# Weight-scale computation regrouped: paired scales in the input projection, FFN first-block scales taken from the QKV sums pass, and related schedule shifts

A Trainium2 kernel in Tile, reviewed for correctness before it was run.

## The reference

~~~python
import math
import jax, jax.numpy as jnp
from jax import lax
import numpy as np
D_MODEL = 1024
BATCH = 1
SEQ = 1024
DEPTH = 2
GRID_W = 64
CTX_LEN = 256
N_EVEN = (DEPTH + 1) // 2
N_ODD = DEPTH // 2
D_FF = -(-8 * D_MODEL // (3 * 256)) * 256
RMS_EPS = 1e-6
FOURIER_CH = D_MODEL // 2
FOURIER_GROUPS = 4
FOURIER_GDIM = FOURIER_CH // FOURIER_GROUPS
HY_CH = D_MODEL - FOURIER_CH
HY_ORDER = 2
HY_SHORT = 3
HY_BANDS = 16
HY_EMB = 1 + 2 * HY_BANDS
HY_FILTER_HID = 64
HY_FAST_DECAY = 0.3
HY_SLOW_DECAY = 1.5
HY_DECAY_TARGET = 1e-2
AB_IN = FOURIER_CH + (HY_ORDER + 1) * HY_CH
NA_HEADS = 16
NA_HEAD_DIM = D_MODEL // NA_HEADS
NA_KH_MAX = 8
NA_KW = 16
NA_QCOLS = NA_KW
NA_KCOLS = 2 * NA_KW
kernel_name = "hybrid_fnet_hyena_natten_dit"
def rms_norm(x, g):
    x32 = x.astype(jnp.float32)
    y = x32 * lax.rsqrt(jnp.mean(x32 * x32, axis=-1, keepdims=True) + RMS_EPS)
    return (y * g.astype(jnp.float32)).astype(x.dtype)
def ada_mod(cond, w, b):
    m = (jax.nn.silu(cond) @ w + b)[..., None, :]
    return jnp.split(m, 6, axis=-1)
def modulate(h, shift, scale):
    return h * (1.0 + scale) + shift
def swiglu(u, w_gate, w_up, w_down):
    return (jax.nn.silu(u @ w_gate) * (u @ w_up)) @ w_down
def fourier_mix(p):
    B_, L, _ = p.shape
    g = p.astype(jnp.float32).reshape(B_, L, FOURIER_GROUPS, FOURIER_GDIM).transpose(0, 2, 1, 3)
    f = jnp.fft.fft2(g, norm="ortho").real
    return f.transpose(0, 2, 1, 3).reshape(B_, L, FOURIER_CH).astype(p.dtype)
def short_conv(u, w, b):
    K, C = w.shape
    pad = K // 2
    y = lax.conv_general_dilated(u, w[:, None, :].astype(u.dtype), (1,), [(pad, K - 1 - pad)],
                                 dimension_numbers=("NWC", "WIO", "NWC"), feature_group_count=C)
    return y + b.astype(u.dtype)
def hyena_filters(L, w1, b1, freq, w2, b2, w3):
    f32 = jnp.float32
    w1, b1, freq, w2, b2, w3 = (a.astype(f32) for a in (w1, b1, freq, w2, b2, w3))
    t01 = jnp.linspace(0.0, 1.0, L, dtype=f32)[:, None]
    bands = jnp.linspace(1e-4, HY_BANDS - 1, HY_BANDS, dtype=f32)[None, :]
    ang = (2.0 * math.pi / L) * jnp.arange(L, dtype=f32)[:, None] * bands
    z = jnp.concatenate([t01, jnp.cos(ang), -jnp.sin(ang)], axis=-1)
    h = jnp.sin(freq * (z @ w1 + b1))
    h = jnp.sin(freq * (h @ w2 + b2))
    h = (h @ w3).reshape(L, 2, HY_ORDER, HY_CH)
    max_decay = math.log(HY_DECAY_TARGET) / HY_FAST_DECAY
    min_decay = math.log(HY_DECAY_TARGET) / HY_SLOW_DECAY
    deltas = jnp.abs(jnp.linspace(min_decay, max_decay, HY_CH, dtype=f32))
    h = h * jnp.exp(-t01 * deltas)[:, None, None, :]
    h = h / jnp.sum(jnp.abs(h), axis=(0, 1), keepdims=True)
    fwd, bwd = h[:, 0], h[:, 1]
    return jnp.concatenate([fwd, jnp.zeros_like(fwd[:1]), bwd[:0:-1]], axis=0)
def long_conv(u, filt, skip):
    L = u.shape[1]
    uf = jnp.fft.rfft(u, n=2 * L, axis=1)
    ff = jnp.fft.rfft(filt, n=2 * L, axis=0)
    y = jnp.fft.irfft(uf * ff[None], n=2 * L, axis=1)[:, :L]
    return y + u * skip
def hyena_mix(p, conv_w, conv_b, w1, b1, freq, w2, b2, w3, skip):
    L = p.shape[1]
    z = short_conv(p, conv_w, conv_b).astype(jnp.float32)
    x1, x2, v = jnp.split(z, 3, axis=-1)
    filt = hyena_filters(L, w1, b1, freq, w2, b2, w3)
    skip = skip.astype(jnp.float32)
    v = x1 * long_conv(v, filt[:, 0], skip[0])
    v = x2 * long_conv(v, filt[:, 1], skip[1])
    return v.astype(p.dtype)
def mixer_ab(u, w_in, w_out, conv_w, conv_b, w1, b1, freq, w2, b2, w3, skip):
    p = u @ w_in
    y_f = fourier_mix(p[..., :FOURIER_CH])
    y_h = hyena_mix(p[..., FOURIER_CH:], conv_w, conv_b, w1, b1, freq, w2, b2, w3, skip)
    return jnp.concatenate([y_f, y_h], axis=-1) @ w_out
def dense_attention(q, k, v):
    s = jnp.einsum("bqhd,bkhd->bhqk", q, k).astype(jnp.float32) * (q.shape[-1] ** -0.5)
    p = jax.nn.softmax(s, axis=-1).astype(v.dtype)
    return jnp.einsum("bhqk,bkhd->bqhd", p, v)
def neighbourhood_attention(q, k, v, kc, vc, rpb):
    B_, L, H, dh = q.shape
    rows = L // GRID_W
    kh = min(NA_KH_MAX, rows)
    scale = dh ** -0.5
    n_chunk = GRID_W // NA_QCOLS
    qcol = np.arange(GRID_W).reshape(n_chunk, NA_QCOLS)
    kstart = np.clip(qcol[:, 0] - NA_KW // 2, 0, GRID_W - NA_KCOLS)
    kcol = kstart[:, None] + np.arange(NA_KCOLS)
    wstart = np.clip(qcol - NA_KW // 2, 0, GRID_W - NA_KW)
    col_ok = (kcol[:, None, :] >= wstart[:, :, None]) & (kcol[:, None, :] < wstart[:, :, None] + NA_KW)
    dc = np.clip(kcol[:, None, :] - qcol[:, :, None] + NA_KW - 1, 0, 2 * NA_KW - 2)
    qg = q.reshape(B_, rows, GRID_W, H, dh)
    kg = k.reshape(B_, rows, GRID_W, H, dh)
    vg = v.reshape(B_, rows, GRID_W, H, dh)
    n_loc = kh * NA_KCOLS
    def row_block(r):
        rs = jnp.clip(r - kh // 2, 0, rows - kh)
        q_r = lax.dynamic_index_in_dim(qg, r, axis=1, keepdims=False).reshape(B_, n_chunk, NA_QCOLS, H, dh)
        k_b = lax.dynamic_slice_in_dim(kg, rs, kh, axis=1)[:, :, kcol]
        v_b = lax.dynamic_slice_in_dim(vg, rs, kh, axis=1)[:, :, kcol]
        dr = rs + jnp.arange(kh) - r + (NA_KH_MAX - 1)
        bias = rpb[:, dr[None, None, :, None], dc[:, :, None, :]].astype(jnp.float32)
        s_loc = jnp.einsum("bcqhd,bicjhd->bhcqij", q_r, k_b).astype(jnp.float32) * scale + bias[None]
        s_loc = jnp.where(col_ok[:, :, None, :], s_loc, -jnp.inf)
        s_ctx = jnp.einsum("bcqhd,bjhd->bhcqj", q_r, kc).astype(jnp.float32) * scale
        s = jnp.concatenate([s_loc.reshape(B_, H, n_chunk, NA_QCOLS, n_loc), s_ctx], axis=-1)
        p = jax.nn.softmax(s, axis=-1).astype(v.dtype)
        p_loc = p[..., :n_loc].reshape(B_, H, n_chunk, NA_QCOLS, kh, NA_KCOLS)
        o = (jnp.einsum("bhcqij,bicjhd->bcqhd", p_loc, v_b)
             + jnp.einsum("bhcqj,bjhd->bcqhd", p[..., n_loc:], vc))
        return o.reshape(B_, GRID_W, H, dh)
    out = lax.map(row_block, jnp.arange(rows))
    return out.transpose(1, 0, 2, 3, 4).reshape(B_, L, H, dh)
def mixer_na(u_lat, u_ctx, w_qkv, w_out, rpb, with_ctx_out):
    B_, L, _ = u_lat.shape
    heads = lambda t: t.reshape(t.shape[0], t.shape[1], NA_HEADS, NA_HEAD_DIM)
    q, k, v = (heads(t) for t in jnp.split(u_lat @ w_qkv, 3, axis=-1))
    kc, vc = (heads(t) for t in jnp.split(u_ctx @ w_qkv[:, D_MODEL:], 2, axis=-1))
    y_lat = neighbourhood_attention(q, k, v, kc, vc, rpb).reshape(B_, L, D_MODEL) @ w_out
    if not with_ctx_out:
        return y_lat, None
    qc = heads(u_ctx @ w_qkv[:, :D_MODEL])
    y_ctx = dense_attention(qc, kc, vc).reshape(u_ctx.shape) @ w_out
    return y_lat, y_ctx
def setup_inputs(seed: int = 0) -> dict:
    key = jax.random.key(seed)
    ks = jax.random.split(key, 26)
    D = D_MODEL
    def nrm(k, shape, s):
        return jax.random.normal(k, shape, jnp.float32) * s
    return {
        "x": nrm(ks[0], (BATCH, SEQ, D), 1.0),
        "c": nrm(ks[1], (BATCH, D), 1.0),
        "ctx": nrm(ks[2], (BATCH, CTX_LEN, D), 1.0),
        "c_ctx": nrm(ks[3], (D,), 1.0),
        "ada_w": nrm(ks[4], (DEPTH, D, 6 * D), 0.5 * D ** -0.5),
        "ada_b": nrm(ks[5], (DEPTH, 6 * D), 0.02),
        "norm1_g": 1.0 + nrm(ks[6], (DEPTH, D), 0.02),
        "norm2_g": 1.0 + nrm(ks[7], (DEPTH, D), 0.02),
        "ffn_w_gate": nrm(ks[8], (DEPTH, D, D_FF), D ** -0.5),
        "ffn_w_up": nrm(ks[9], (DEPTH, D, D_FF), D ** -0.5),
        "ffn_w_down": nrm(ks[10], (DEPTH, D_FF, D), D_FF ** -0.5),
        "ab_w_in": nrm(ks[11], (N_EVEN, D, AB_IN), D ** -0.5),
        "ab_w_out": nrm(ks[12], (N_EVEN, FOURIER_CH + HY_CH, D), D ** -0.5),
        "hy_conv_w": nrm(ks[13], (N_EVEN, HY_SHORT, (HY_ORDER + 1) * HY_CH), HY_SHORT ** -0.5),
        "hy_conv_b": nrm(ks[14], (N_EVEN, (HY_ORDER + 1) * HY_CH), 0.02),
        "hy_f_w1": nrm(ks[15], (N_EVEN, HY_EMB, HY_FILTER_HID), HY_EMB ** -0.5),
        "hy_f_b1": nrm(ks[16], (N_EVEN, HY_FILTER_HID), 0.02),
        "hy_f_freq": 1.0 + nrm(ks[17], (N_EVEN, HY_FILTER_HID), 0.02),
        "hy_f_w2": nrm(ks[18], (N_EVEN, HY_FILTER_HID, HY_FILTER_HID), HY_FILTER_HID ** -0.5),
        "hy_f_b2": nrm(ks[19], (N_EVEN, HY_FILTER_HID), 0.02),
        "hy_f_w3": nrm(ks[20], (N_EVEN, HY_FILTER_HID, 2 * HY_ORDER * HY_CH), HY_FILTER_HID ** -0.5),
        "hy_bias": nrm(ks[21], (N_EVEN, HY_ORDER, HY_CH), 0.5),
        "na_w_qkv": nrm(ks[22], (N_ODD, D, 3 * D), D ** -0.5),
        "na_w_out": nrm(ks[23], (N_ODD, D, D), D ** -0.5),
        "na_rpb": nrm(ks[24], (N_ODD, NA_HEADS, 2 * NA_KH_MAX - 1, 2 * NA_KW - 1), 0.1),
        "final_g": 1.0 + nrm(ks[25], (D,), 0.02),
    }
def reference(x, c, ctx, c_ctx, ada_w, ada_b, norm1_g, norm2_g, ffn_w_gate, ffn_w_up, ffn_w_down,
              ab_w_in, ab_w_out, hy_conv_w, hy_conv_b, hy_f_w1, hy_f_b1, hy_f_freq, hy_f_w2, hy_f_b2,
              hy_f_w3, hy_bias, na_w_qkv, na_w_out, na_rpb, final_g):
    h_lat, h_ctx = x, ctx
    for i in range(DEPTH):
        last = i == DEPTH - 1
        even = i % 2 == 0
        j = i // 2
        need_ctx = (not last) or (not even)
        sh1, sc1, g1, sh2, sc2, g2 = ada_mod(c, ada_w[i], ada_b[i])
        u_lat = modulate(rms_norm(h_lat, norm1_g[i]), sh1, sc1)
        if need_ctx:
            csh1, csc1, cg1, csh2, csc2, cg2 = ada_mod(c_ctx, ada_w[i], ada_b[i])
            u_ctx = modulate(rms_norm(h_ctx, norm1_g[i]), csh1, csc1)
        if even:
            ab = (ab_w_in[j], ab_w_out[j], hy_conv_w[j], hy_conv_b[j], hy_f_w1[j], hy_f_b1[j],
                  hy_f_freq[j], hy_f_w2[j], hy_f_b2[j], hy_f_w3[j], hy_bias[j])
            y_lat = mixer_ab(u_lat, *ab)
            y_ctx = None if last else mixer_ab(u_ctx, *ab)
        else:
            y_lat, y_ctx = mixer_na(u_lat, u_ctx, na_w_qkv[j], na_w_out[j], na_rpb[j], not last)
        h_lat = h_lat + g1 * y_lat
        h_lat = h_lat + g2 * swiglu(modulate(rms_norm(h_lat, norm2_g[i]), sh2, sc2),
                                    ffn_w_gate[i], ffn_w_up[i], ffn_w_down[i])
        if not last:
            h_ctx = h_ctx + cg1 * y_ctx
            h_ctx = h_ctx + cg2 * swiglu(modulate(rms_norm(h_ctx, norm2_g[i]), csh2, csc2),
                                         ffn_w_gate[i], ffn_w_up[i], ffn_w_down[i])
    return rms_norm(h_lat, final_g)
_drawn_inputs = setup_inputs
def setup_inputs(seed=0):
    import zlib
    import numpy as np
    out = dict(_drawn_inputs(seed))
    spreads = {}
    factors = {'norm1_g': 8.0,
     'norm2_g': 6.653,
     'hy_conv_b': 8.0,
     'hy_f_w1': 3.333,
     'hy_f_b1': 8.0,
     'hy_f_freq': 8.0,
     'hy_f_w2': 2.947,
     'hy_f_b2': 8.0,
     'hy_f_w3': 3.165,
     'na_rpb': 8.0,
     'final_g': 2.813}
    for name, (base, spread) in spreads.items():
        noise = np.random.default_rng([zlib.crc32(name.encode()), seed]).standard_normal(out[name].shape)
        drawn = base * np.exp(spread * noise) if base else spread * noise
        out[name] = __import__('jax').numpy.asarray(drawn.astype(out[name].dtype))
    for name, factor in factors.items():
        out[name] = (out[name] * factor).astype(out[name].dtype)
    return out
~~~

## The kernel before

This version passed the check below.

Parts that the change does not touch are left out, as marked.

~~~python
import math
from contextlib import ExitStack, nullcontext
import numpy as np
import concourse.bass as bass
import concourse.tile as tile
from concourse import mybir
from concourse.masks import make_identity
F32 = mybir.dt.float32
F32R = mybir.dt.float32r
F16 = mybir.dt.float16
BF16 = mybir.dt.bfloat16
AF = mybir.ActivationFunctionType
ALU = mybir.AluOpType
AX = mybir.AxisListType.X
MUL, ADD, SUB, MAX, MIN = ALU.mult, ALU.add, ALU.subtract, ALU.max, ALU.min
P = 128
D = 1024
KB = D // P
LAT = 1024
CTX = 256
NFB = 22
HC = 512
NEG = -1.0e30
EPS = 1e-6
PCS = (2, 0, 1)
WID = {0: 512, 1: 512, 2: 256, 3: 256, 4: 256}
OFF = {0: 0, 1: 512, 3: 512, 4: 768}
KSTART = (0, 8, 24, 32)
PAD_C, PAD_T, SHIFT = 192, 160, 16
BOPS = ("B11", "B21", "T2", "T1", "T3", "B22", "T4")
def _f32(a):
    return np.ascontiguousarray(a, dtype=np.float32)
def _hi(x):
    u = _f32(x).view(np.uint32).astype(np.int64)
    return ((((u + 0x7FF + ((u >> 12) & 1)) >> 12) << 12).astype(np.uint32)).view(np.float32)
def _hilo(x64):
    h = _hi(_f32(x64))
    return h, _f32(x64 - h.astype(np.float64))
def _parts16(x64):
    h = x64.astype(np.float16)
    return h, (x64 - h.astype(np.float64)).astype(np.float16)
# ... lines 42 to 50 left out
def hyena_consts(L):
    f = np.float32
    H = L // 2
# ... lines 54 to 88 left out
    hw = 256 if H >= 256 else H
    inv = np.zeros((H // hw, 4, P, nb, 512), np.float16)
    for i, m in enumerate(vi):
        off = 0 if hw == 256 else (0, 128, 128, 0)[i]
        for j, part in enumerate(_parts16(m)):
            for h in range(H // hw):
                for fb in range(nb):
                    inv[h, i, :, fb, j * 256 + off:j * 256 + off + hw] = part[fb * P:(fb + 1) * P, h * hw:(h + 1) * hw]
    return dict(za=z[ia].T, zb=z[ib].T, wa=wa, wb=wb, ff=fwd(ff, False), vf=fwd(vf, True), vi=inv)
def fourier_consts(L):
    H = L // 2
# ... lines 100 to 162 left out
class Builder:
    def __init__(self, ctx, tc, a, out, taps=None, stop=None):
# ... lines 165 to 167 left out
        self.cp = ent(tc.tile_pool(name="cp", bufs=1))
        self.p4 = ent(tc.tile_pool(name="p4", bufs=20))
        self.p2 = ent(tc.tile_pool(name="p2", bufs=34))
        self.pg = ent(tc.tile_pool(name="pg", bufs=4))
        self.pt = ent(tc.tile_pool(name="pt", bufs=6))
        self.pko = ent(tc.tile_pool(name="pk", bufs=4))
        self.pw = ent(tc.tile_pool(name="pw", bufs=2))
        self.pp = ent(tc.tile_pool(name="pp", bufs=6, space=bass.MemoryType.PSUM))
        self.pq = ent(tc.tile_pool(name="pq", bufs=2, space=bass.MemoryType.PSUM))
        self.dr = ent(tc.tile_pool(name="dr", bufs=1, space=bass.MemoryType.DRAM))
        self.pad(self.cp, PAD_C)
        self.k = self.mk = self.pk = 0
        self.banks = 8
        self.sq, self.wsc, self.uslot = {}, {}, {}
    def pad(self, pool, w):
        self.nc.gpsimd.memset(pool.tile([P, w], F32, name="pad", tag="pad", bufs=1), 0.0)
    def follow(self, ins):
        return self.tc.issue_after(ins) if ins is not None else nullcontext()
    def nm(self, s):
        self.k += 1
        return f"{s}_{self.k}"
    def S4(self, dt=F32, w=1024):
        return self.p4.tile([P, w], dt, tag="s4", name=self.nm("s4"))
    def S2(self, dt=F32, w=512):
        return self.p2.tile([P, w], dt, tag="s2", name=self.nm("s2"))
    def G(self, dt=F32, w=512):
        return self.pg.tile([P, w], dt, tag="g", name=self.nm("g"))
    def T(self, dt=F32, w=512):
# ... lines 196 to 198 left out
        return self.pt.tile([P, w], dt, tag="t", name=self.nm("t"))
    def TK(self, dt=F32, w=512):
        return self.pko.tile([P, w], dt, tag="tk", name=self.nm("tk"))
    def PS(self):
        self.pk = (self.pk + 1) % self.banks
        return self.PQ() if self.pk >= 6 else self.pp.tile([P, 512], F32, tag="ps", name=self.nm("ps"))
    def PP(self):
        return self.pp.tile([P, 512], F32, tag="ps", name=self.nm("ps"))
    def PQ(self):
        return self.pq.tile([P, 512], F32, tag="pq", name=self.nm("pq"))
    def C(self, w, dt=F32, p=P):
        return self.cp.tile([p, w], dt, name=self.nm("c"), tag=self.nm("ct"))
    def DR(self, shape, dt=F32):
        return self.dr.tile(shape, dt, name=self.nm("d"), tag=self.nm("dt"))
    def ld(self, out, in_):
        self.last_ld = self.nc.sync.dma_start(out, in_).ins
    def lda(self, out, in_):
        self.nc.scalar.dma_start(out, in_)
    def ldr(self, out, in_):
        self.last_ldr = self.nc.gpsimd.dma_start(out, in_).ins
    def tap(self, name, ap):
# ... lines 220 to 230 left out
    def pair2(self, tags=("wh", "wl")):
        return [self.pw.tile([P, 1024], F32R, tag=g, name=self.nm(n)) for g, n in zip(tags, ("wh", "wl"))]
    def shifted(self, tag, name, w=1024):
        return self.pw.tile([P, 1056], F32R, tag=tag, name=self.nm(name))[:, SHIFT:SHIFT + w]
# ... lines 235 to 240 left out
    def weights(self, src, w=1024, cut=False, keep=None, wide=False, load=None):
        st = self.S4() if wide else self.pw.tile([P, 1024], F32, tag="ws", name=self.nm("ws"))
# ... lines 243 to 249 left out
    def mat(self, w, dt=F32R):
        self.mk ^= 1
        return self.pw.tile([P, w], dt, tag=("wh", "wl")[self.mk], name=self.nm("mat"))
    def cmat(self, w, src, view=None, small=False, shift=False):
# ... lines 254 to 258 left out
        st = self.pw.tile([P, w], F16, tag="ws", name=self.nm("cs"))
# ... lines 260 to 277 left out
    def new_act(self, pcs=PCS, wide=True, blocks=range(KB)):
# ... lines 279 to 295 left out
        return act
    def new_half(self, act, keys):
        w = WID[keys[0][1]]
        t = self.S4(F16, 2048) if w == 512 else self.S2(F16, 1024)
# ... lines 300 to 302 left out
    def weights16(self, src, scale, w=1024, cut=False, load=None):
        st = self.pw.tile([P, 1024], F32, tag="ws", name=self.nm("ws"))
        hi, lo = (self.pw.tile([P, 1024], F16, tag=g, name=self.nm(g)) for g in ("wh", "wl"))
# ... lines 306 to 365 left out
    def ada_group(self, l, m, conds, where):
        nc, a = self.nc, self.a
        for nb in range(m * 8, m * 8 + 8):
# ... lines 369 to 376 left out
            for c in reversed(conds):
# ... lines 378 to 382 left out
                half = self.pt.tile([P, 2], F32, tag="ah", name=self.nm("ah"))
# ... lines 384 to 408 left out
    def rms_begin(self, pc, accs=None, c0=0):
# ... lines 410 to 417 left out
        c = self.pt.tile([P, 16], F32, tag="st", name=self.nm("st"))
# ... lines 419 to 437 left out
    def norm_block(self, x, b, pc, l, m, act, r):
# ... lines 439 to 445 left out
        nc.vector.scalar_tensor_tensor(lo, t[:, :w], sh, hi.bitcast(F32), op0=ADD, op1=SUB)
    def norm_half(self, x, b, pc, act, r, cols):
        nc = self.nc
        w = WID[pc]
# ... lines 450 to 460 left out
    def filter_mlp(self):
# ... lines 462 to 497 left out
        self.sgn = self.S2(F32R)
        self.ldr(self.sgn, a["sgn"][:, :512])
        self.alt = self.C(4, F32R)
        self.ldr(self.alt, a["sgn"][:, 512:516])
        self.skip = self.C(8)
        self.ld(self.skip, a["skip"])
# ... lines 504 to 644 left out
    def short_conv(self, acc, hb, inv):
        nc = self.nc
        st = self.pt.tile([P, 16], F32, tag="st", name=self.nm("st"))
        nc.vector.tensor_scalar(st[:, 0:3], self.cw.rearrange("p (i h) -> p h i", h=12)[:, hb, 0:3], inv, None, op0=MUL)
        w0, w1, w2 = (st[:, i:i + 1] for i in range(3))
        bb = self.cw[:, 36 + hb:37 + hb]
        z = {}
        for pc in (0, 1, 2):
            w = WID[pc]
            t = self.S2()
            z[pc] = t
            nc.scalar.activation(t[:, :w], acc[pc][:, :w], AF.Identity, scale=w1, bias=bb)
            nc.vector.scalar_tensor_tensor(t[:, 1:w], acc[pc][:, 0:w - 1], w0, t[:, 1:w], op0=MUL, op1=ADD)
            nc.vector.scalar_tensor_tensor(t[:, 0:w - 1], acc[pc][:, 1:w], w2, t[:, 0:w - 1], op0=MUL, op1=ADD)
# ... lines 659 to 661 left out
    def in_proj(self, u, fill):
# ... lines 663 to 668 left out
        order = [0, 1, 2, 3, 4, 5, 6, 7, 8, 9, 12, 13, 14, 15, 10, 11]
        front = self.fourier_front()
        next(front)
        sums, cols = self.sums_of, self.wcol
        staged, scales, ready = {}, {}, {}
        def stage(k):
            if k < 16:
                staged[k] = self.S4()
                self.ld(staged[k], a["w_in"][order[k]])
                self.abs_sums([staged[k]], sums[:, k:k + 1])
        def scale(k):
            if k < 16:
                scales[k] = self.scale_cols(sums[:, k:k + 1], cols, 3 * k)
        def halves(k):
            if k < 16:
                t = [self.pw.tile([P, 1024], F16, tag=g, name=self.nm(g)) for g in ("wh", "wl")]
                self.half_split(staged.pop(k), scales[k][0], *t)
                ready[k] = t
        stage(0)
        scale(0)
        stage(1)
        scale(1)
        halves(0)
        for k, nb in enumerate(order):
            stage(k + 2)
            halves(k + 1)
            acc = self.lin(*ready.pop(k), 0, range(KB), u, PCS)
            scale(k + 2)
            inv = scales[k][1]
            for g, n in fill:
                for _ in range(n):
                    next(g, None)
            if nb < 4:
                self.p01 = [self.S2(), self.S2()]
                for pc in PCS:
                    t = self.S2(F32, 256) if pc == 2 else self.p01[pc]
                    w = WID[pc]
                    nc.scalar.mul(t[:, :w], acc[pc][:, :w], inv)
                    if pc == 2:
                        self.ld(self.pd[nb], t)
# ... lines 709 to 713 left out
            hb = nb - 4
            z = self.short_conv(acc, hb, inv)
            if hb < 8:
                for pc in PCS:
# ... lines 718 to 729 left out
    def hy_forward(self, sq, o):
        nc, a = self.nc, self.a
        PS, T = (self.PS, self.T) if sq == "l" else (self.PQ, self.T)
        nb = 4 if sq == "l" else 1
        H = nb * P
# ... lines 735 to 746 left out
        Y = self.Y[(sq, o)] = {}
        for cls in (0, 1):
            for fb in range(nb):
# ... lines 750 to 770 left out
                for kind, (x0, x1, op) in enumerate((((c, fr), (s, g), SUB), ((c, g), (s, fr2), ADD))):
# ... lines 772 to 775 left out
                    if nb == 4:
                        key = (kind, cls, fb // 2)
                        if key not in Y:
                            Y[key] = (self.S4(F32R), self.S4(F32R))
                        hi, lo = (q[:, (fb % 2) * 512:(fb % 2) * 512 + 512] for q in Y[key])
                    else:
                        hi, lo = self.S2(F32R), self.S2(F32R)
# ... lines 783 to 785 left out
    def hy_inverse(self, sq, o, y):
        nc, a = self.nc, self.a
        PS, T = (self.PS, self.T) if sq == "l" else (self.PQ, self.T)
        nb = 4 if sq == "l" else 1
        H = nb * P
        hw = 256 if sq == "l" else 128
        Y = self.Y[(sq, o)]
# ... lines 793 to 903 left out
    def fourier_load(self, sq):
        cg = self.S2(F32R)
        self.ldr(cg[:, :256], self.a["cg_" + sq][0])
        self.ldr(cg[:, 256:], self.a["cg_" + sq][1])
        cgf = self.S2(F32, P)
        self.ld(cgf, self.a["cgf_" + sq])
# ... lines 910 to 929 left out
    def fourier_send(self, prs, cg, g):
        c = 0
        for parts in self.channels(prs, cg, 4, self.PS):
            for t in parts:
                w = t.shape[1]
                self.ldr(self.fd[g][:, c:c + w], t.bitcast(F32))
                c += w
        yield
    def fourier_out(self, oe, oo, raw, H, T):
        nc = self.nc
        L = 2 * H
# ... lines 941 to 950 left out
    def fourier_l(self, y):
# ... lines 952 to 960 left out
        for i in (0, 1):
            for b in range(4):
                m = self.S4(F32R)
                self.ldr(m[:, :512], a["fc_l"][i, b, 0])
                self.ldr(m[:, 512:], a["fc_l"][i, b, 1])
                mats[(i, b)] = m
        load_ops(1)
# ... lines 968 to 998 left out
    def fourier_c(self, y):
# ... lines 1000 to 1002 left out
        for i in range(3):
            m = self.S2(F32R)
            self.ldr(m[:, :256], a["fc_c"][i, 0])
            self.ldr(m[:, 256:], a["fc_c"][i, 1])
            mats[i] = m
        raws = []
# ... lines 1009 to 1028 left out
    def out_proj(self, wname, y, groups, h, l, m, after, fill):
# ... lines 1030 to 1036 left out
        for pcs in groups:
# ... lines 1038 to 1047 left out
            after(pcs)
    def pair(self, key):
        if self.spare is None:
            t = self.S4(F16, 2048)
# ... lines 1052 to 1054 left out
        t = (t[:, :512], t[:, 512:1024])
        self.X[key] = t
        return t
    def half_split(self, src, scale, hi, lo):
        nc = self.nc
        nc.scalar.activation(hi, src, AF.Copy, scale=scale)
        nc.vector.scalar_tensor_tensor(lo, src, scale, hi, op0=MUL, op1=SUB)
    def operand_scale(self, l, m, conds):
        nc = self.nc
        if m not in self.uslot:
# ... lines 1065 to 1067 left out
        for c in conds:
# ... lines 1069 to 1073 left out
            nc.vector.scalar_tensor_tensor(b[:, c:c + 1], v[:, 2 * c + 1:2 * c + 2], 32.01, v[:, 2 * c:2 * c + 1],
                                           op0=MUL, op1=ADD)
        if len(conds) > 1:
            nc.vector.tensor_tensor(b[:, 0:1], b[:, 0:1], b[:, 1:2], MAX)
        nc.gpsimd.partition_all_reduce(v[:, 0:1], b[:, 0:1], channels=P, reduce_op=bass.bass_isa.ReduceOp.max)
        nc.vector.tensor_scalar(us[:, 1:2], v[:, 0:1], 1e-30, 1.0 / 8192.0, op0=MAX, op1=MUL)
        nc.vector.reciprocal(us[:, 0:1], us[:, 1:2])
        cols = {}
        for c in conds:
            t = cols[c] = slot[:, 12 + 16 * c:28 + 16 * c]
            nc.vector.tensor_scalar(t, self.ada[(l, c)][:, m * 8:m * 8 + 16], us[:, 0:1], None, op0=MUL)
        return cols, us[:, 1:2]
    def abs_sums(self, tiles, st):
        junk = self.T(BF16, 1024)
        for k, t in enumerate(tiles):
            self.nc.scalar.activation(junk[:, :t.shape[1]], t, AF.Abs, scale=2.0 ** -15, accum_out=st[:, k:k + 1])
    def qkv_sums(self):
        a = self.a
        self.qs = self.C(32)
        src = [a["wv"][ch, kp] for ch in range(2) for kp in range(4)]
        src += [a[n][b] for n in ("wq", "wk", "w_out2") for b in range(KB)]
        for k, x in enumerate(src):
            t = self.S4()
            self.ldr(t, x)
            self.abs_sums([t], self.qs[:, k:k + 1])
            if k % 2:
                yield
    def qkv_scales(self):
        nc = self.nc
        bounds = self.over_partitions(self.qs.rearrange("p (i k) -> p i k", k=1))
        t = self.C(8)
        nc.vector.tensor_reduce(t[:, :4], bounds.rearrange("p (i k) -> p i k", k=8), axis=AX, op=MAX)
        nc.vector.tensor_scalar(t[:, :4], t[:, :4], 1e-30, None, op0=MAX)
        nc.vector.reciprocal(t[:, 4:8], t[:, :4])
        self.u1col, usi = self.operand_scale(1, 0, (0, 1))
        c = self.C(3)
        nc.vector.tensor_scalar(c[:, 2:3], t[:, 1:2], usi, 0.125, op0=MUL, op1=MUL)
        nc.vector.tensor_scalar(c[:, 0:1], c[:, 2:3], t[:, 2:3], usi, op0=MUL, op1=MUL)
        nc.vector.tensor_scalar(c[:, 1:2], t[:, 0:1], t[:, 3:4], usi, op0=MUL, op1=MUL)
        self.wscale = {n: t[:, 4 + j:5 + j] for j, n in enumerate(("wv", "wq", "wk", "w_out2"))}
        self.qinv, self.oinv = c[:, 0:1], c[:, 1:2]
    def over_partitions(self, sums):
        st = self.pt.tile([P, 16], F32, tag="st", name=self.nm("st"))
        n = sums.shape[1]
        sb = st.bitcast(BF16)[:, :n]
        with self.nc.allow_low_precision(reason="a bound, within a factor of two"):
            self.nc.vector.tensor_reduce(sb, sums, axis=AX, op=ADD)
        ps = self.PS()
        self.mm(ps[:, :n], self.ones.bitcast(BF16)[:, 1::2], sb, True, True)
        return ps[:, :n]
    def weight_scale(self, tiles):
        st = self.pt.tile([P, 16], F32, tag="st", name=self.nm("st"))
        self.abs_sums(tiles, st)
        return self.scale_cols(st[:, :len(tiles)], self.wcol, 3 * len(self.wsc))
    def scale_cols(self, sums, cols, k):
        nc = self.nc
        ps = self.over_partitions(sums.rearrange("p (i k) -> p i k", i=1))
        s, b, inv = (cols[:, k + j:k + j + 1] for j in range(3))
        nc.vector.tensor_scalar(b, ps, 1e-30, None, op0=MAX)
        nc.vector.reciprocal(s, b)
        nc.vector.tensor_scalar(inv, b, self.usi, None, op0=MUL)
        return s, inv
    def wino_first(self, h, l, m, r):
        nc = self.nc
        self.X, self.raw, self.spare = {}, {}, None
        for j in range(4):
            for b in (j, j + 4):
                t = self.S2()
                sh, sc = self.ucol[0][:, b:b + 1], self.ucol[0][:, 8 + b:9 + b]
                nc.vector.scalar_tensor_tensor(t, h.ap(0, b, 0), sc, r, op0=MUL, op1=MUL)
                hi, lo = self.pair(("B11" if b < 4 else "B21", j))
# ... lines 1145 to 1148 left out
    def wino_second(self, h, l, m, r):
        nc = self.nc
        dsh = self.C(4)
        ad = self.ucol[0]
        nc.vector.tensor_tensor(dsh, ad[:, 4:8], ad[:, 0:4], SUB)
        def out(key, j, src):
            hi, lo = self.pair((key, j))
            nc.scalar.copy(hi, src)
            nc.vector.tensor_tensor(lo, src, hi, SUB)
# ... lines 1158 to 1194 left out
    def first_row(self, st, scale):
        t = [self.pw.tile([P, 1024], F16, tag=g, name=self.nm(g)) for g in ("wh", "wl")]
        self.half_split(st, scale, *t)
        wh, wl = t
        return {"A11": (wh[:, :512], wl[:, :512]), "A12": (wh[:, 512:], wl[:, 512:])}
    def wino_weights(self, key, done=None, half=None):
        nc = self.nc
        l, i, m = key
        w = self.a[("gate", "up")[m]]
        src = [w[l, 2 * i], w[l, 2 * i + 1]]
        st = []
# ... lines 1206 to 1211 left out
        else:
            st = [self.pw.tile([P, 1024], F32, tag="ws", name=self.nm("ws")), self.S4()]
            for t, x in zip(st, src):
                self.ld(t, x)
            a11, a12, a21, a22 = (t[:, c:c + 512] for t in st for c in (0, 512))
        if key not in self.wsc:
            self.wsc[key] = self.weight_scale(st)
        scale = self.wsc[key][0]
        yield
        w = self.first_row(st[0], scale) if done is None else done
        yield w
        def op(key, x):
            t = self.S2(F16, 1024)
            self.half_split(x, scale, t[:, :512], t[:, 512:])
            w[key] = (t[:, :512], t[:, 512:])
        s1, s2 = self.T(), self.T()
        nc.vector.tensor_tensor(s1, a21, a22, ADD)
# ... lines 1229 to 1275 left out
    def wino_begin(self, l, i, m, tile, ctile=None):
        key = (l, i, m)
        if key not in self.wsc:
            g = self.wino_weights(key)
            next(g)
            w = next(g)
        else:
            st = self.pw.tile([P, 1024], F32, tag="ws", name=self.nm("ws"))
            self.ld(st, self.a[("gate", "up")[m]][l, 2 * i])
            w = self.first_row(st, self.wsc[key][0])
        s = Steps(self.wino_steps(w, tile, ctile))
        s.w, s.whole = w, False
        s.to(2)
        return s
    def ffn(self, l, u, h, hs, second, after, keep=None, begun={}):
# ... lines 1291 to 1296 left out
        sums_of = self.sums_of
        def sums(i):
            w = a["down"][l]
            t = [self.S2() for _ in range(4)]
            a21, a22, a11, a12 = t
            with self.follow(self.last_ld):
                for x, (k, r) in zip(t, ((0, 1), (1, 1), (0, 0), (1, 0))):
                    self.ld(x, w[2 * i + k, r])
# ... lines 1305 to 1310 left out
            for k, x in (("S1", a22), ("S2", a11), ("S3", a21), ("S4", a12)):
                self.ldr(sops[i][k], x)
        todo = iter(())
        if l == 0:
            self.pad(self.pt, PAD_T)
        if u is not None:
            for fb in range(NFB):
                wide = 3 if fb < NFB - 2 else 2
                gh, gl = self.weights(a["gate"][l, fb], wide=wide)
                uh, ul = self.weights(a["up"][l, fb], wide=wide)
                lo = self.last_lo
                ga = self.lin(gh, gl, 0, range(KB), u, (2,))[2]
# ... lines 1323 to 1332 left out
            todo = (x for m in range(6) for x in self.ada_group(1, m, (0, 1) if m < 2 else (0,), "s4"))
        def finish(i, gate):
            up = self.res
            inv = self.wsc[(l, i, 1)][1]
# ... lines 1337 to 1421 left out
    def down(self, l, scales, bops, sops, hidc, hs, h, todo, after, keep):
# ... lines 1423 to 1524 left out
        if l == 0:
# ... lines 1526 to 1529 left out
            for kb in range(NFB):
# ... lines 1531 to 1538 left out
                f = self.pw.tile([P, 1024], F32, tag="ws", name=self.nm("ws")) if kb % 3 < 2 else self.S4()
# ... lines 1540 to 1593 left out
    def attn_prep(self, pr, u):
# ... lines 1595 to 1607 left out
        def value(c):
# ... lines 1609 to 1618 left out
            t = self.S2(F16, 1024)
            nc.scalar.activation(t[:, :w], st[:, :w], AF.Copy, scale=self.vs)
            nc.vector.scalar_tensor_tensor(t[:, w:2 * w], st[:, :w], self.vs, t[:, :w], op0=MUL, op1=SUB)
            vt.append(t)
# ... lines 1623 to 1626 left out
        for pc in (0, 1, 2):
            for i, s in enumerate(lin(*wk, pc, acc)):
                if i == 3:
                    value(len(vt))
                if pc == 1 and i == 6:
                    wq = self.weights16(a["wq"][pr], self.wscale["wq"])
# ... lines 1633 to 1640 left out
        for pc in (0, 1):
            for i, s in enumerate(lin(*wq, pc, acc, by_chunk)):
                if i == 3:
                    value(len(vt))
                if pc == 1 and i == 3 and pr < 7:
                    nxt = self.weights16(a["wk"][pr + 1], self.wscale["wk"])
                yield s
            for hd in (0, 1):
# ... lines 1649 to 1652 left out
                for t in (qh, ql):
                    self.ldr(t[other].bitcast(F32), t[own].bitcast(F32))
                qs[(hd, pc)] = (qh, ql)
        self.aw = nxt
        self.prep[pr] = (qs, kk, kc, vt)
        yield 0.1
    def attn_load(self, pr):
        qs, kk, kc, vt = self.prep[pr]
        for hf in (0, 1):
            osb = {}
            for hd in (0, 1):
                for c0 in (0, 2):
                    yield self.attn_item(pr * 2 + hd, hd, hf, c0, qs[(hd, hf)], kk[hd], kc[:, hd * 256:hd * 256 + 256], vt,
                                         osb, pr if hd == 1 and c0 == 2 else None)
    def attention(self, u, fill):
# ... lines 1668 to 1675 left out
        for k in range(64 + ahead):
            it = next(load, None)
            if it is not None:
                items.append(it)
            for stage in range(3):
                i = k - ahead - stage
                if 0 <= i < 64:
                    next(items[i], None)
                while done < (k * 3 + stage + 5) * n / 24:
                    done += next(prep)
        for it in items[-2:]:
# ... lines 1687 to 1691 left out
    def attn_item(self, head, hd, hf, c0, qs, kk, kc, vt, osb, out):
# ... lines 1693 to 1696 left out
        for i in (0, 1):
            c = c0 + i
            b = self.G(F32, 384)
            self.ldr(b, a["bias"][head, hf, c])
            bias.append(b)
            q = [t[:, c * P:(c + 1) * P] for t in qs]
            for part in (0, 1):
                self.mm(pctx[:, i * 256:i * 256 + 256], q[part], kc, part == 0, part == 1)
        for i in (0, 1):
            c = c0 + i
            q = [t[:, c * P:(c + 1) * P] for t in qs]
            ps = self.PS()
            for part in (0, 1):
# ... lines 1710 to 1713 left out
        st = self.pt.tile([P, 16], F32, tag="st", name=self.nm("st"))
# ... lines 1715 to 1717 left out
        for i in (0, 1):
# ... lines 1719 to 1721 left out
            nc.scalar.activation(pc[:, i * 256:i * 256 + 256], pctx[:, i * 256:i * 256 + 256], AF.Exp,
                                 bias=nm[:, i:i + 1], accum_out=s2[:, i:i + 1])
            nc.scalar.activation(bias[i], bias[i], AF.Exp, bias=nm[:, i:i + 1], accum_out=s1[:, i:i + 1])
        nc.vector.tensor_tensor(s1, s1, s2, ADD)
        nc.vector.reciprocal(rv, s1)
# ... lines 1727 to 1758 left out
        for i in (0, 1):
            c = c0 + i
            nc.scalar.activation(osb[hf][:, c * P + hd * 64:c * P + hd * 64 + 64], o[:, i * 64:(i + 1) * 64],
                                 AF.Copy, scale=rv[:, i:i + 1])
        if out is not None:
            self.attn_out(out, hf, osb[hf])
        yield
    def attn_out(self, pr, hf, osb):
# ... lines 1767 to 1772 left out
        nc.vector.tensor_tensor(t[:, 512:], ps, t[:, :512], SUB)
        self.ldr(self.od[pr][hf], t)
    def load_x(self, pc):
        a = self.a
# ... lines 1777 to 1789 left out
    def run(self):
# ... lines 1791 to 1798 left out
                        next(g, None)
        def drain(g):
            for _ in g:
                pass
        xs, rs = {}, {}
        def norms():
            rows = []
            for i in (8, 9, 0, 1, 2, 3, 4, 5, 6, 7):
                rows.append((i, self.S4()))
                self.ld(rows[-1][1], a["x_row"][i])
            yield
            sq = self.C(10)
            for i, t in rows:
                nc.scalar.activation(t, t, AF.Square, accum_out=sq[:, i:i + 1])
            nc.scalar.activation(sq, sq, AF.Sqrt, scale=1.0 / D, bias=self.eps)
            nc.vector.reciprocal(sq, sq)
            yield
            for pc in PCS:
                w = WID[pc]
                t = self.T()
                for j in range(w // P):
                    i = OFF.get(pc, LAT) // P + j
                    nc.scalar.mul(t[:, j * P:(j + 1) * P], self.ident, sq[:, i:i + 1])
                ps = self.PS()
                self.mm(ps[:, :w], self.ones, t[:, :w], True, True)
                rs[pc] = self.S2()
# ... lines 1825 to 1840 left out
            for k, (b, pc) in enumerate(seq):
                if pc == 0:
                    self.new_half(u, ((b, 0), (b, 1)))
                elif pc == 2 and b % 2 == 0:
                    self.new_half(u, ((b, 2), (b + 1, 2)))
                if k + ahead < len(seq):
                    load(*seq[k + ahead])
                self.norm_half(x[(b, pc)], b, pc, u, rs[pc], self.u0col)
# ... lines 1849 to 1858 left out
        for _ in range(8):
            next(ada1)
        with self.tc.issue_after(self.clamp), self.tc.issue_after(self.sin):
            next(fr)
        for i, _ in enumerate(fr):
            next(ada1, None)
            if i in (0, 4):
                next(ng)
        drain(ada1)
        self.u0col, self.usi = self.operand_scale(0, 0, (0, 1))
        fr = self.filter_raw("l", raws["l"], (1,))
        for i, _ in enumerate(self.filter_spectrum("l", 0, raws["l"][0])):
            if i >= 2:
                next(fr, None)
            if i >= 7:
                next(ng)
        weave(self.filter_spectrum("l", 1, raws["l"][1]), (ng, 1))
        drain(ng)
        self.load_cond()
        ada = (x for m in (2, 3, 4, 5) for x in self.ada_group(0, m, (0, 1), "s4l"))
        filt = (x for g in (self.filter_raw("c", raws["c"]), self.filter_spectrum("c", 0, raws["c"][0]),
                            self.filter_spectrum("c", 1, raws["c"][1])) for x in g)
        for i in range(8):
            self.tap(f"u{i}", u.ap(0, i, 0))
        self.in_proj(u, ((filt, 1), (ada, 2)))
        drain(ada)
        for _ in filt:
# ... lines 1886 to 1927 left out
        def spill(h, hs, pcs):
            for pc in pcs:
                for b in range(KB):
                    self.ldr(hs[b][:, pc * 512:pc * 512 + WID[pc]], h.ap(0, b, pc))
        rest = []
        def after1(pcs):
            spill(h, hs0, pcs)
            if 0 in pcs:
                uf.t.update(self.new_act(pcs=(2,)).t)
                rs = self.rms(pcs)
                for b in range(KB):
                    self.norm_block({b: h.ap(0, b, 2)}, b, 2, 0, 3, uf, rs[0])
                load_h((1,))
                self.ucol, self.usi = self.operand_scale(0, 3, (0, 1))
                for _ in self.wino_first(h, 0, 3, rs[1]):
                    pass
            else:
                rest.append(self.rms((1,))[0])
        load_h((2, 0))
        self.out_proj("w_out", y, [(2, 0), (1,)], h, 0, 2, after1, self.qkv_sums())
        for b in range(8):
            self.tap(f"h1_{b}", h.ap(0, b, 0))
        u1 = Act()
        hd = [self.DR([P, LAT]) for _ in range(KB)]
        def after2(pc):
            c = self.rms_begin(pc)
            yield
# ... lines 1955 to 1957 left out
                if b % 2 == 0:
                    self.new_half(u1, ((b, pc), (b + 1, pc)))
                self.norm_half(h3.ap(0, b, pc), b, pc, u1, r, self.u1col)
                if b % 2:
                    yield
        h3 = Act()
        self.ffn(0, uf, h3, hs0, (x for r in rest for x in self.wino_second(h, 0, 3, r)), after2, hd)
        for b in range(8):
            self.tap(f"h2_{b}", h.ap(0, b, 0))
        for i, _ in enumerate(self.values(u1)):
            if i < 6:
                next(self.last, None)
        h2, o, h4 = Act(), Act(), Act()
        ot = {}
        def load_o(b, pcs, load=None):
            if 0 in pcs:
                ot[b] = self.S4(F16, 2048)
            for pc in pcs:
                t = ot[b][:, pc * 1024:pc * 1024 + 1024]
                (load or self.ldr)(t, self.od[b][pc])
                for part in (0, 1):
                    o.put(part, b, pc, t[:, part * 512:part * 512 + 512])
        def add_h(nb, pc, acc):
            t = h2.ap(0, nb, pc)
            nc.vector.scalar_tensor_tensor(t, acc, self.g2col[:, nb:nb + 1], t, op0=MUL, op1=ADD)
        def load_h2(nb, pc):
            t = self.S2()
            self.ldr(t, hd[nb][:, pc * 512:pc * 512 + 512])
            h2.put(0, nb, pc, t)
        def by_row(x):
            return x.rearrange("p (h r c) -> p r h c", r=8, h=4)
        def first_part(pc):
            for nb in range(KB):
                wh, wl = self.weights16(a["w_out2"][nb, :, :768], self.wscale["w_out2"], 768, load=None if pc else self.ldr)
                acc = self.PQ() if pc == 0 else self.PS()
                for kb in range(6):
# ... lines 1994 to 2009 left out
            for i in (0, 1):
                wh, wl = self.weights16(a["w_out2"][4 * i:4 * i + 4, :, 768:].rearrange("n p k -> p n k"),
                                        self.wscale["w_out2"], 1024, True)
                for j in range(4):
                    acc = self.lin(wh, wl, j * 256, (6, 7), o, (pc,), by_row)
                    add_h(4 * i + j, pc, acc[pc])
                    self.square(h2.ap(0, 4 * i + j, pc), 4 * i + j, pc)
        last_part(0)
        spill(h2, hs1, (0,))
        for i, _ in enumerate(first_part(1)):
            if i == 2:
                c = self.rms_begin(0)
            if i == 3:
                self.ucol, self.usi = self.operand_scale(1, 3, (0,))
            if i == 5:
                first = self.wino_first(h2, 1, 3, self.rms_end(0, c))
            if i > 5 and i % 3 == 1:
                next(first, None)
        sums = {}
        drain(self.wino_weights((1, 0, 0), sums, self.G))
        last_part(1)
        spill(h2, hs1, (1,))
        def scale_out(pc, r):
            w = WID[pc]
            n = 512 // w
            for b0 in range(0, KB, n):
                t = self.G()
                for j in range(n):
                    b = b0 + j
                    nc.vector.scalar_tensor_tensor(t[:, j * w:(j + 1) * w], h4.ap(0, b, pc), self.gs[:, 32 + b:33 + b],
                                                   r[:, :w], op0=MUL, op1=MUL)
                (self.ldr if pc == 0 or b0 % 4 else self.ld)(
                    self.out[b0:b0 + n, :, OFF[pc]:OFF[pc] + w].rearrange("b p t -> p b t"),
                    t.rearrange("p (b t) -> p b t", b=n))
                if pc or b0 % 2:
                    yield
        def after4(pc):
# ... lines 2047 to 2052 left out
            sq = self.TK()
            nc.scalar.activation(sq[:, c0:c0 + 256], h4.ap(0, KB - 1, pc), AF.Square)
            yield from scale_out(pc, self.rms_end(pc, self.rms_begin(pc, [self.sq[1][0], sq], c0), False))
        begun = {(0, 0): self.wino_begin(1, 0, 0, self.G)}
        c = self.rms_begin(1)
        begun[(0, 1)] = self.wino_begin(1, 0, 1, self.TK)
        r1 = self.rms_end(1, c)
        begun[(0, 0)].w.update(sums)
        begun[(0, 0)].whole = True
        begun[(1, 0)] = self.wino_begin(1, 1, 0, self.G, self.TK)
        begun[(1, 1)] = self.wino_begin(1, 1, 1, self.TK, self.S2)
        self.ffn(1, None, h4, hs1, self.wino_second(h2, 1, 3, r1), after4, begun=begun)
def host_layout(i):
# ... lines 2066 to 2083 left out
    o["w_out2"] = wblk(f["na_w_out"][0])
    o["gate"] = np.stack([wblk(f["ffn_w_gate"][l]) for l in range(2)])
    o["up"] = np.stack([wblk(f["ffn_w_up"][l]) for l in range(2)])
    o["down"] = f["ffn_w_down"].reshape(2, NFB, P, 2, 512).transpose(0, 1, 3, 2, 4)
    qkv = f["na_w_qkv"][0]
# ... lines 2089 to 2097 left out
    o["mlpv"] = np.stack([np.tile(f[k][0], 2) for k in ("hy_f_b1", "hy_f_b2", "hy_f_freq")], axis=1)
# ... lines 2099 to 2118 left out
def kernel(**inputs):
# ... lines 2120 to 2124 left out
    for name, v in arrays.items():
        v = np.ascontiguousarray(v)
        feeds["in_" + name] = v
        aps[name] = nc.dram_tensor("in_" + name, v.shape, mybir.dt.from_np(v.dtype), kind="ExternalInput").ap()
    out = nc.dram_tensor("out_t", (KB, P, LAT), F32, kind="ExternalOutput").ap()
    with tile.TileContext(nc, schedule_with_timeline_sim=True) as tc:
        with ExitStack() as ctx:
            Builder(ctx, tc, aps, out).run()
    r = _run(nc, [feeds], core_ids=[0])
# ... lines 2134 to 2136 left out
~~~

## The change

The change takes small scale computations off the critical path. The input projection now reduces two weight blocks' absolute sums in one cross-partition matmul. The first FFN blocks of both layers get their sums during the layer-0 output projection, so their scales are ready before the Winograd FFN starts. The layer-1 operand scale moves ahead of attention, the row-norm squares queue behind earlier ScalarE work, and the constant-pool pad shrinks to pay for the wider sums tile.

~~~diff
--- before.py
+++ after.py
@@ -25,9 +25,9 @@
 PCS = (2, 0, 1)
 WID = {0: 512, 1: 512, 2: 256, 3: 256, 4: 256}
 OFF = {0: 0, 1: 512, 3: 512, 4: 768}
 KSTART = (0, 8, 24, 32)
-PAD_C, PAD_T, SHIFT = 192, 160, 16
+PAD_C, PAD_T, SHIFT = 176, 160, 16
 BOPS = ("B11", "B21", "T2", "T1", "T3", "B22", "T4")
 def _f32(a):
     return np.ascontiguousarray(a, dtype=np.float32)
 def _hi(x):
@@ -677,24 +677,27 @@
                 self.ld(staged[k], a["w_in"][order[k]])
                 self.abs_sums([staged[k]], sums[:, k:k + 1])
         def scale(k):
             if k < 16:
-                scales[k] = self.scale_cols(sums[:, k:k + 1], cols, 3 * k)
+                s, inv = self.scale_cols(sums[:, k:k + 2], cols, 3 * k, 2)
+                for j in (0, 1):
+                    scales[k + j] = (s[:, j:j + 1], inv[:, j:j + 1])
         def halves(k):
             if k < 16:
                 t = [self.pw.tile([P, 1024], F16, tag=g, name=self.nm(g)) for g in ("wh", "wl")]
                 self.half_split(staged.pop(k), scales[k][0], *t)
                 ready[k] = t
         stage(0)
+        stage(1)
         scale(0)
-        stage(1)
-        scale(1)
+        stage(2)
         halves(0)
         for k, nb in enumerate(order):
-            stage(k + 2)
+            stage(k + 3)
             halves(k + 1)
             acc = self.lin(*ready.pop(k), 0, range(KB), u, PCS)
-            scale(k + 2)
+            if k % 2 == 0:
+                scale(k + 2)
             inv = scales[k][1]
             for g, n in fill:
                 for _ in range(n):
                     next(g, None)
@@ -1088,20 +1091,30 @@
         for k, t in enumerate(tiles):
             self.nc.scalar.activation(junk[:, :t.shape[1]], t, AF.Abs, scale=2.0 ** -15, accum_out=st[:, k:k + 1])
     def qkv_sums(self):
         a = self.a
-        self.qs = self.C(32)
+        self.qs = self.C(44)
         src = [a["wv"][ch, kp] for ch in range(2) for kp in range(4)]
         src += [a[n][b] for n in ("wq", "wk", "w_out2") for b in range(KB)]
-        for k, x in enumerate(src):
+        for l, i in ((0, 0), (1, 0), (1, 1)):
+            src += [a[n][l, 2 * i + k] for n in ("gate", "up") for k in (0, 1)]
+        for j, k in enumerate((32, 33, 34, 35, *range(32), *range(36, 44))):
             t = self.S4()
-            self.ldr(t, x)
+            self.ldr(t, src[k])
             self.abs_sums([t], self.qs[:, k:k + 1])
-            if k % 2:
+            if j % 3 == 2:
                 yield
+        yield
+    def first_scales(self, l):
+        keys = [(l, i, m) for i in range(l + 1) for m in (0, 1)]
+        n, k = len(keys), 3 * len(self.wsc)
+        q = self.qs[:, 32 + 4 * l:36 + 8 * l]
+        s, inv = self.scale_cols(q, self.wcol, k, n)
+        for j, key in enumerate(keys):
+            self.wsc[key] = (s[:, j:j + 1], inv[:, j:j + 1])
     def qkv_scales(self):
         nc = self.nc
-        bounds = self.over_partitions(self.qs.rearrange("p (i k) -> p i k", k=1))
+        bounds = self.over_partitions(self.qs[:, :32].rearrange("p (i k) -> p i k", k=1))
         t = self.C(8)
         nc.vector.tensor_reduce(t[:, :4], bounds.rearrange("p (i k) -> p i k", k=8), axis=AX, op=MAX)
         nc.vector.tensor_scalar(t[:, :4], t[:, :4], 1e-30, None, op0=MAX)
         nc.vector.reciprocal(t[:, 4:8], t[:, :4])
@@ -1124,12 +1137,12 @@
     def weight_scale(self, tiles):
         st = self.pt.tile([P, 16], F32, tag="st", name=self.nm("st"))
         self.abs_sums(tiles, st)
         return self.scale_cols(st[:, :len(tiles)], self.wcol, 3 * len(self.wsc))
-    def scale_cols(self, sums, cols, k):
+    def scale_cols(self, sums, cols, k, n=1):
         nc = self.nc
-        ps = self.over_partitions(sums.rearrange("p (i k) -> p i k", i=1))
-        s, b, inv = (cols[:, k + j:k + j + 1] for j in range(3))
+        ps = self.over_partitions(sums.rearrange("p (i k) -> p i k", i=n))
+        s, b, inv = (cols[:, k + n * j:k + n * j + n] for j in range(3))
         nc.vector.tensor_scalar(b, ps, 1e-30, None, op0=MAX)
         nc.vector.reciprocal(s, b)
         nc.vector.tensor_scalar(inv, b, self.usi, None, op0=MUL)
         return s, inv
@@ -1807,10 +1820,11 @@
                 rows.append((i, self.S4()))
                 self.ld(rows[-1][1], a["x_row"][i])
             yield
             sq = self.C(10)
-            for i, t in rows:
-                nc.scalar.activation(t, t, AF.Square, accum_out=sq[:, i:i + 1])
+            with self.follow(self.last_hi):
+                for i, t in rows:
+                    nc.scalar.activation(t, t, AF.Square, accum_out=sq[:, i:i + 1])
             nc.scalar.activation(sq, sq, AF.Sqrt, scale=1.0 / D, bias=self.eps)
             nc.vector.reciprocal(sq, sq)
             yield
             for pc in PCS:
@@ -1869,9 +1883,9 @@
         fr = self.filter_raw("l", raws["l"], (1,))
         for i, _ in enumerate(self.filter_spectrum("l", 0, raws["l"][0])):
             if i >= 2:
                 next(fr, None)
-            if i >= 7:
+            if i >= 11:
                 next(ng)
         weave(self.filter_spectrum("l", 1, raws["l"][1]), (ng, 1))
         drain(ng)
         self.load_cond()
@@ -1938,8 +1952,9 @@
                 for b in range(KB):
                     self.norm_block({b: h.ap(0, b, 2)}, b, 2, 0, 3, uf, rs[0])
                 load_h((1,))
                 self.ucol, self.usi = self.operand_scale(0, 3, (0, 1))
+                self.first_scales(0)
                 for _ in self.wino_first(h, 0, 3, rs[1]):
                     pass
             else:
                 rest.append(self.rms((1,))[0])
@@ -1966,8 +1981,11 @@
             self.tap(f"h2_{b}", h.ap(0, b, 0))
         for i, _ in enumerate(self.values(u1)):
             if i < 6:
                 next(self.last, None)
+            if i == 6:
+                self.ucol, self.usi = self.operand_scale(1, 3, (0,))
+                self.first_scales(1)
         h2, o, h4 = Act(), Act(), Act()
         ot = {}
         def load_o(b, pcs, load=None):
             if 0 in pcs:
@@ -2018,10 +2036,8 @@
         spill(h2, hs1, (0,))
         for i, _ in enumerate(first_part(1)):
             if i == 2:
                 c = self.rms_begin(0)
-            if i == 3:
-                self.ucol, self.usi = self.operand_scale(1, 3, (0,))
             if i == 5:
                 first = self.wino_first(h2, 1, 3, self.rms_end(0, c))
             if i > 5 and i % 3 == 1:
                 next(first, None)
~~~

## The check

The check is the build for the chip, then a run in the instruction-level simulator with its race detector on. The run must end, and the outputs must be finite and agree with the reference within bounds. The ways it can end:

A. it passes
B. a data race: two accesses to the same memory (SBUF, PSUM or DRAM) that nothing orders, a PSUM bank conflict among them
C. a semaphore race: a wait that different increments can meet, or an increment or clear that is not ordered with a wait and can change what the wait sees
D. deadlock or hang: instructions wait on each other for ever, whether the build finds the cycle, the simulator stops, or the run times out
E. NaN or inf turns up in an output or on the way
F. wrong values: finite, but they differ from the reference by more than the check allows
G. a read of memory that was never written or still holds another tile's data, or an access out of bounds
H. the build refuses the kernel: no space, an operand or instruction that the hardware rules do not allow, or a check of the builder such as low-precision accumulation
I. the chip stops the program with an error

## The review, before the run

**Input-projection trips.** The prologue runs `stage(0)`, `stage(1)`, `scale(0)`, `stage(2)`, `halves(0)`.
- Trip 0 stages 3, splits 1, then `scale(2)` reads `sums[:, 2:4]`, which stages 2 and 3 have written.
- Trip 1 splits 2, using `scales[2]` from trip 0.
- Trip 12 stages 15, and `scale(14)` reads columns 14:16.
- Trip 14 calls `scale(16)`, which the `k < 16` guard skips.

No scale is used before it exists. One more staged S4 is live (three instead of two). Its release depends on the stages of its pair and on `wh`/`wl` turning over, and S4 has 20 slots, eight of them taken by `u`.

**Column layout.** With `n=2`, `cols[:, k + n * j:k + n * j + n]` gives scales at 3k..3k+1, bounds at 3k+2..3k+3 and inverses at 3k+4..3k+5. Pairs step by six, so the last one ends at column 48, as before. `over_partitions` sees `[P, n, 1]` or `[P, n, 2]`, reduces the last axis and returns `ps[:, :n]`. The `n=1` callers are unchanged.

**FFN scales.** `src` appends gate k0,k1 and up k0,k1 for (0,0), (1,0) and (1,1), which become columns 32..43.
- `first_scales(0)` takes 32:36 with n=2, and `first_scales(1)` takes 36:44 with n=4. The key order matches.
- `3 * len(self.wsc)` stays consistent, because n keys occupy 3n columns. If layer 0 has filled its 22 keys, layer 1 starts at 66 and the next key at 78.
- `wcol` columns 0:6 were last used by the input projection, traced earlier; Tile orders the overwrite.
- `qkv_scales` now slices `[:, :32]`, which exactly fits the 32 bf16 columns of `st`.

**Consumers.** `wino_weights` skips `weight_scale` when the key is known. `wino_begin` takes its existing `else` branch, which already served (1,0,0), and it returns the same A11/A12 dictionary. It takes fewer slots than before, since it loads no second row.

**`qkv_sums` counts.** There are 44 items. Yields fall at j=2,5,…,41, which is 14, plus one at the end, so 15 where there used to be 16. Items 32..35 finish by the second advance, well before `after1` runs for group (2, 0) if the fill advances once per output block. All 44 finish on the fifteenth advance. If the hidden loop in `out_proj` makes sixteen bare `next(fill)` calls, the last would raise. Other optional fills shown, such as those in `in_proj`, use `next(g, None)`.

**Earlier `operand_scale(1, 3, (0,))`.** It rewrites `uslot[3]`, last read by layer 0's Winograd operands and weight scales, which are finished by then. Values and attention use `u1col`, `qinv`, `oinv` and `wscale`, not `self.usi`. It needs layer-1 modulation groups 3 and 4, which `ffn(0)` generates as `todo`; the drain is not visible. It also needs `values` to yield at least seven times, which the older `if i < 6` suggests.

**Row squares behind `last_hi`.** `with self.follow(self.last_hi)` adds a same-engine edge to an earlier-traced instruction, so program order alone gives no cycle. The ten S4 row tiles now stay held until `last_hi` runs. That can lock only if `last_hi` needs an S4 slot behind the rows and ten others are held for long. The attribute must also already be set in lines not shown.

**`i >= 11`.** This only delays the generator. `weave` and `drain(ng)` still finish it before `in_proj`.

**Space.** The sums tile grows from 128 to 176 bytes per partition, 192 after 32-byte padding, so by 64. The pad falls from 768 to 704 bytes, also 64. The total is unchanged.

**Races, PSUM, numerics.** All new accesses go through Tile tiles. Each PSUM scale tile is consumed at once by `tensor_scalar`. The bounds are the same sums, only grouped differently.

The place that deserves the least trust is the S4 occupancy around the delayed squares, followed by the fill count in `out_proj`.

A 75%, B 1%, C 1%, D 9%, E 1%, F 4%, G 3%, H 5%, I 1%.

Forecast: A

## The result

The version passed the check. It also gave the right result on a Trainium2 chip.

## Which parts matter

Each of these was run through the same check:

- the change without its part at lines 29 to 29 (from `PAD_C, PAD_T, SHIFT = 192, 160, 16`) of the kernel before: passed the check
- the change without its part at lines 681 to 696 (from `scales[k] = self.scale_cols(sums[:, k:k + 1], cols, 3 * k)`) of the kernel before: passed the check
- the change without its part at lines 1811 to 1812 (from `for i, t in rows:`) of the kernel before: passed the check

## Why

The version passes because every regrouped scale is computed after its sums are written and before its first use in traced order. Tile turns that order into waits.

**Input projection.** The prologue traces `stage(0)`, `stage(1)`, `scale(0)`, `stage(2)`, `halves(0)`. On even trip k, `stage(k + 3)` comes before `scale(k + 2)`, which reads columns k+2 and k+3. Both are written by then.
- Trip 0 makes `scales[2]` and `scales[3]`, and trip 1 is the first to need `scales[2]`.
- Keeping `stage(k + 2)` in the loop with the new prologue would have let the paired scale read a column not yet summed. Not run.
- The old one-at-a-time form also passed, so pairing is not needed for correctness.

**Column layout.** `cols[:, k + n * j:k + n * j + n]` keeps scale, bound and inverse apart. Six columns per pair equals three per key, so `3 * len(self.wsc)` still points at free space. Writing `k + j` with width n would overlap the three groups. Not run.

**FFN sums.** The order `(32, 33, 34, 35, *range(32), *range(36, 44))` puts the four layer-0 columns first, ahead of `first_scales(0)` in `after1`. In plain order they would sit at positions 32 to 35, reached on the eleventh and twelfth advances. If `out_proj` advances its fill once per block, the group (2, 0) gives eight advances. `first_scales(0)` would then be traced before those sums and read unwritten bytes. Not run.

**The slice for `qkv_scales`.** `self.qs[:, :32]` fits the 32 bf16 columns that a 16-column F32 `st` offers, and it divides by 8. All 44 columns would do neither. Not run.

**Which operand scale.** `scale_cols` multiplies by `self.usi`. Each `first_scales` call directly follows an `operand_scale` for m=3 of its own layer. Reversing the two lines would put another operand's factor in the inverses. The second pair sits under `if i == 6`. Were `values` to yield fewer than seven times, layer 1 would keep layer 0's `ucol`.

**Row squares and pad.** The version passed without `with self.follow(self.last_hi)` and also with it. So the edge is not needed for correctness, and holding the ten row tiles longer causes no deadlock. It also passed with `PAD_C` left at 192, so the 64 bytes the pad gives back are not needed for the build to fit.

**Not settled.** No run removes the FFN-sums part, the earlier `operand_scale`, or the `i >= 11` shift. The body of `out_proj`, the yield count of `values` and the place where `last_hi` is set are in lines left out. The pass shows only that they are compatible. Whether any of these changes saves time is not shown, and neither is the purpose of the pad.

## On a chip

A simulator pass alone leaves open hazards that depend on real timing. The Trainium skill, "VectorE: DVE Perf Modes", reports that a Vector instruction can read stale data written by the one before it when no semaphore lies between, and in `scale_cols` a reciprocal and a multiply both read the `b` that a Vector instruction shortly before them wrote, under waits that Tile supplies. Here the stated chip run gave the right result; that does not rule out a hazard that shows under other timing.

## The review in hindsight

The forecast of A was right. The deciding step was the trip-by-trip count in `in_proj`: `scale(k + 2)` on even trips reads columns that `stage(k + 3)` has just completed, and "No scale is used before it exists". The column arithmetic, six per pair and three per key, closed the overlap question. The order of columns 32..35 closed the unwritten-read question, up to the hidden advance rate.

The place it trusted least, S4 occupancy around the delayed squares, turned out harmless: the check passes with and without the `follow` edge. The fill count it also doubted did not stop the version from passing; whether `out_proj` makes a sixteenth advance is in lines left out.

The space count was correct, with 64 bytes added and 64 removed. The run with the old pad shows that this balance was not required. The review did not claim it was, though the stated intent treats the smaller pad as the price of the wider tile.

## What to carry to other kernels

When a scalar computation is batched, recount the software pipeline: every input of the batch must be produced in traced order before the batched read, and every consumer must come after it. Check that the column stride grows with the batch and that the next free index agrees. Where a shared factor such as `self.usi` is rewritten, check that each batched result is computed after its own factor and before the next rewrite. Whether an added ordering edge or a changed pad is needed for correctness has to be checked case by case: here the check passed with each one left out.
